# A change to a kernel

A Trainium2 kernel in Tile. Each change is traced through the code before it is run; then its result is given, and at the end why.

## The inputs

From the reference program:

~~~python
D_MODEL = 1024
BATCH = 1
SEQ = 2048
DEPTH = 1
GRID_W = 64
CTX_LEN = 256
N_MIXERS = 3
MIX_SHORTCONV = 0
MIX_HYENA = 1
MIX_ATTN = 2
CONV_W = 3
EPS = 1e-6
HY_ORDER = 2
HY_EMB = 33
HY_BANDS = (HY_EMB - 1) // 2
HY_FILTER_HIDDEN = 64
HY_FAST_DECAY = 0.3
HY_SLOW_DECAY = 1.5
HY_TARGET = 1e-2
HEAD_DIM = 128
N_Q_HEADS = D_MODEL // HEAD_DIM
N_KV_HEADS = 2
Q_PER_KV = N_Q_HEADS // N_KV_HEADS
AXIS_DIM = HEAD_DIM // 2
ROPE_THETA = 10000.0
Q_BLOCK = 128
N_EXPERTS = 16
EC_CAPACITY_FACTOR = 2
D_EXPERT = D_MODEL
kernel_name = "hybrid_conv_hyena_gqa_ec_moe_dit"
_drawn_inputs = setup_inputs
def setup_inputs(seed: int = 0) -> dict:
    key = jax.random.key(seed)
    ks = iter(jax.random.split(key, 40))
    D, F = D_MODEL, D_EXPERT
    nA, nB, nC = (len(_layers_of(k)) for k in range(N_MIXERS))
    QKV = (N_Q_HEADS + 2 * N_KV_HEADS) * HEAD_DIM
    def nrm(shape, s):
        return jax.random.normal(next(ks), shape, jnp.float32) * s
    return {
        "x": nrm((BATCH, SEQ, D), 1.0),
        "c": nrm((BATCH, D), 1.0),
        "ctx": nrm((BATCH, CTX_LEN, D), 1.0),
        "c_ctx": nrm((D,), 1.0),
        "ada_w": nrm((DEPTH, D, 6 * D), 0.5 * D ** -0.5),
        "ada_b": nrm((DEPTH, 6 * D), 0.01),
        "norm_g": 1.0 + nrm((DEPTH, 2, D), 0.02),
        "sc_w_in": nrm((nA, D, 3 * D), D ** -0.5),
        "sc_conv": nrm((nA, CONV_W, D), CONV_W ** -0.5),
        "sc_w_out": nrm((nA, D, D), D ** -0.5),
        "hy_w_in": nrm((nB, D, (HY_ORDER + 1) * D), D ** -0.5),
        "hy_conv": nrm((nB, CONV_W, (HY_ORDER + 1) * D), CONV_W ** -0.5),
        "hy_f_w1": nrm((nB, HY_EMB, HY_FILTER_HIDDEN), HY_EMB ** -0.5),
        "hy_f_b1": nrm((nB, HY_FILTER_HIDDEN), 0.02),
        "hy_f_w2": nrm((nB, HY_FILTER_HIDDEN, HY_FILTER_HIDDEN), HY_FILTER_HIDDEN ** -0.5),
        "hy_f_b2": nrm((nB, HY_FILTER_HIDDEN), 0.02),
        "hy_f_w3": nrm((nB, HY_FILTER_HIDDEN, 2 * HY_ORDER * D), HY_FILTER_HIDDEN ** -0.5),
        "hy_sin_freq": 1.0 + nrm((nB, HY_FILTER_HIDDEN), 0.02),
        "hy_skip": nrm((nB, HY_ORDER, D), 1.0),
        "hy_w_out": nrm((nB, D, D), D ** -0.5),
        "at_w_qkv": nrm((nC, D, QKV), D ** -0.5),
        "at_q_g": 1.0 + nrm((nC, HEAD_DIM), 0.02),
        "at_k_g": 1.0 + nrm((nC, HEAD_DIM), 0.02),
        "at_w_o": nrm((nC, N_Q_HEADS * HEAD_DIM, D), (N_Q_HEADS * HEAD_DIM) ** -0.5),
        "moe_router": nrm((DEPTH, D, N_EXPERTS), D ** -0.5),
        "moe_w_gate": nrm((DEPTH, N_EXPERTS, D, F), D ** -0.5),
        "moe_w_up": nrm((DEPTH, N_EXPERTS, D, F), D ** -0.5),
        "moe_w_down": nrm((DEPTH, N_EXPERTS, F, D), F ** -0.5),
    }
def setup_inputs(seed=0):
    import zlib
    import numpy as np
    out = dict(_drawn_inputs(seed))
    spreads = {}
    factors = {'ada_b': 3.664, 'norm_g': 4.03}
    for name, (base, spread) in spreads.items():
        noise = np.random.default_rng([zlib.crc32(name.encode()), seed]).standard_normal(out[name].shape)
        drawn = base * np.exp(spread * noise) if base else spread * noise
        out[name] = jnp.asarray(drawn.astype(out[name].dtype))
    for name, factor in factors.items():
        out[name] = (out[name] * factor).astype(out[name].dtype)
    return out
~~~

## The kernel

This version passes the check below. Parts that the changes do not touch are left out, as marked.

~~~python
from contextlib import ExitStack
import concourse.bass as bass
import concourse.tile as tile
from concourse import mybir
from concourse._compat import with_exitstack
F32 = mybir.dt.float32
F32R = mybir.dt.float32r
BF = mybir.dt.bfloat16
I32 = mybir.dt.int32
U16 = mybir.dt.uint16
AF = mybir.ActivationFunctionType
ALU = mybir.AluOpType
AX = mybir.AxisListType
PSUM = bass.MemoryType.PSUM
P = 128
D = 1024
L = 2048
E = 16
CAP = 256
KD = D // P
NB = L // P
NQ = 4
QT = L // NQ
EPS = 1e-6
LOW = 14
N_HI = 8
N_LO = 7
NF = 2
FEW = 21
LOW_FEW = 13
# ... lines 31 to 36 stand in the diff
def block_kernel(ctx: ExitStack, tc, x, c, ada_w, ada_b, norm_g, w_in, conv, w_out, router, wg, wu, wd, out):
    nc = tc.nc
    ctx.enter_context(tc.manual_schedule())
    consts = ctx.enter_context(tc.tile_pool(name="consts", bufs=1))
    wpool = ctx.enter_context(tc.tile_pool(name="weights", bufs=1))
    mm = ctx.enter_context(tc.tile_pool(name="mm", bufs=6, space=PSUM))
    tp = ctx.enter_context(tc.tile_pool(name="tp", bufs=2, space=PSUM))
    small = ctx.enter_context(tc.tile_pool(name="small", bufs=2))
    n_raw, n_split = 3, 8
# ... lines 46 to 51 stand in the diff
    nc.vector.tensor_scalar(identf, jp, 0.0, None, op0=ALU.is_equal)
    ones_f = consts.tile([P, P], F32, name="ones_f")
    nc.vector.memset(ones_f, 1.0)
    spacer = consts.tile([1, 1], F32, name="spacer")
    mhalf = consts.tile([P, 1], F32, name="mhalf")
    nc.gpsimd.memset(mhalf, -0.5)
    def row_cols(name, parts, eng=nc.sync):
        t = consts.tile([P, P], F32, name=name)
        nc.gpsimd.memset(t, 0.0)
        r = 0
        for src, offset, n in parts:
            eng.dma_start(t[r:r + n], dram(src, offset, [[P, n], [1, P]]))
            r += n
        return t, r
    def to_cols(name, t, r):
        pt = tp.tile([P, P], F32, name="prow", tag="tp")
        nc.tensor.transpose(pt, t, identf)
        cols = consts.tile([P, r], F32, name=name)
        nc.vector.tensor_copy(cols, pt[:, 0:r])
# ... lines 71 to 73 left out
    nc.scalar.activation(s_col, c_col, AF.Exp, scale=-1.0)
    nc.vector.tensor_scalar(s_col, s_col, 1.0, None, op0=ALU.add)
    nc.vector.reciprocal(s_col, s_col)
    nc.vector.tensor_mul(s_col, s_col, c_col)
    A1 = consts.tile([P, 8], F32, name="A1")
    sh1 = consts.tile([P, 8], F32, name="sh1")
    g2b = consts.tile([P, D], F32, name="g2b")
# ... lines 81 to 89 left out
    def constants(scratch):
        before = consts.tile([P, P], BF, name="before")
        nc.vector.tensor_scalar(before, jp, 0.0, None, op0=ALU.is_gt)
# ... lines 93 to 108 left out
        same, _ = group_of("same", 3, E - 1, [[1, E], [0, 8]])
        sameq, _ = group_of("sameq", 3, NF - 1, [[0, P // (8 * NF)], [1, NF], [0, 8]])
        rep, repf = group_of("rep", 5, 3, [[1, 4]])
        block, _ = group_of("block", 5, 3, [[1, 4], [0, 32]])
        tri = consts.tile([P, P], BF, name="tri")
        nc.vector.tensor_mul(tri, block.bitcast(F32), before)
        mult = consts.tile([P, 5], F32, name="mult")
        nc.gpsimd.iota(mult, pattern=[[4, 5]], base=1, channel_multiplier=0, allow_small_or_imprecise_dtypes=True)
        nc.vector.tensor_scalar(mult, mult, repf, None, op0=ALU.add)
        stepq = consts.tile([P, N_FEW[0] + N_FEW[1], 3], F32, name="stepq")
        biasq = consts.tile([P, N_FEW[0] + N_FEW[1], 2], F32, name="biasq")
        for i in range(N_FEW[0] + N_FEW[1]):
            lo = i >= N_FEW[0]
            unit = 1.0 if lo else float(1 << LOW_FEW)
            st = unit * float(FEW) ** (N_FEW[0] + lo * N_FEW[1] - 1 - i)
# ... lines 124 to 132 left out
        bias = consts.tile([P, N_HI + N_LO, 2], F32, name="bias")
        for i in range(N_HI + N_LO):
            st = (1 << LOW) * 4.0 ** (N_HI - 1 - i) if i < N_HI else 4.0 ** (N_HI + N_LO - 1 - i)
# ... lines 136 to 152 left out
    pieces, n_load, n_high, n_done = [], 6, 6, 6
    ws_of = {}
    def add_piece(src, offset, ap, shape):
        pieces.append((src, offset, ap, shape))
        return len(pieces) - 1
    raws, more = {}, []
    def depth():
        return n_raw + (2 if more else 0)
    load_by = [nc.sync]
    def load_piece(i):
        src, offset, ap, shape = pieces[i]
# ... lines 164 to 169 left out
        load_by[0].dma_start(t, dram(src, offset, ap))
        raws[i] = t
    load_end = [6]
    def load_to(i):
        nonlocal n_load
        while n_load <= min(i, len(pieces) - 1, load_end[0] - 1):
            load_piece(n_load)
            n_load += 1
    def split_high(i):
        nonlocal n_high
        while n_high <= min(i, len(pieces) - 1):
            load_to(n_high)
            t = wpool.tile([P, 2] + pieces[n_high][3], F32R, name="ws", tag="ws", bufs=n_split)
            nc.scalar.activation(t[:, 0], raws[n_high], AF.Copy)
            ws_of[n_high] = t
            n_high += 1
    def split_low(i, eng=None, part=0, n=1):
        nonlocal n_done
        split_high(i)
        t, raw = ws_of[i], raws[i]
        w = pieces[i][3][-1] // n
        s = slice(part * w, (part + 1) * w)
        (eng or nc.vector).tensor_sub(t[:, 1, ..., s], raw[..., s], t[:, 0, ..., s].bitcast(F32))
        if part == n - 1:
            raws.pop(i)
            n_done += 1
            load_to(i + depth())
    def split_to(i, eng=None):
        while n_done <= min(i, len(pieces) - 1):
# ... lines 199 to 208 stand in the diff
        for kk in range(KD // 2):
            for mm_ in (m if isinstance(m, tuple) else (m,)):
                w_moe[mm_, e, h, kk] = add_piece((wg, wu, wd)[mm_], (e * D + 2 * kk * P) * D + h * QT,
                                                 [[D, P], [P * D, 2], [1, QT]], [2, QT])
    for e in range(E + 1):
        for h in range(2):
            if e < E:
                add_moe((0, 1), e, h)
            if e:
                add_moe(2, e - 1, h)
    def rstd_of(src, junk, eng=None):
        ss = small.tile([P, 2], F32, name="ss", tag="ss", bufs=4)
        if eng:
            eng.scalar_tensor_tensor(junk, src, 1.0, src, op0=ALU.mult, op1=ALU.mult, accum_out=ss[:, 0:1])
        else:
            nc.scalar.activation(junk, src, AF.Square, accum_out=ss[:, 0:1])
        nc.gpsimd.tensor_scalar(ss[:, 1:2], ss[:, 0:1], 1.0 / D, EPS, op0=ALU.mult, op1=ALU.add)
        r = small.tile([P, 1], F32, name="rstd", tag="rstd", bufs=6)
        nc.gpsimd.tensor_tensor(r, ss[:, 1:2], mhalf, op=ALU.pow)
        return r
    def keys_of(tile_, pS, low):
        n = pS.shape[1]
# ... lines 231 to 237 left out
    def small_tile(name, bufs=2, n=1, dt=F32):
# ... lines 239 to 245 left out
    def search_few(scratch, keys, work):
# ... lines 247 to 249 left out
        for part in range(2):
# ... lines 251 to 256 left out
            for i in range(N_FEW[part]):
                it, last = first_it + i, i == N_FEW[part] - 1
                st = unit * float(FEW) ** (N_FEW[part] - 1 - i)
                cnt = small_tile("cntq", 2, 5)
                for j in (3, 4, 0, 1, 2):
                    hit = scratch(j, n)
                    if j < 3:
                        nc.vector.scalar_tensor_tensor(hit, key, neg, stepq[:, it, j:j + 1].to_broadcast([P, n]),
                                                       op0=ALU.add, op1=ALU.is_ge, accum_out=cnt[:, j:j + 1])
                    else:
                        with nc.allow_low_precision(reason="integers up to 256"):
                            nc.scalar.activation(hit, key, AF.Sign, bias=nb[:, j - 3:j - 2],
# ... lines 269 to 275 left out
                if not last:
                    nbase = small_tile("nbase", n=2)
                    nc.vector.tensor_scalar(nbase, biasq[:, it + 1], neg, None, op0=ALU.add)
# ... lines 279 to 281 left out
                if not last:
                    nb = small_tile("nb", n=2)
                    nc.vector.scalar_tensor_tensor(nb, hd[:, 20:21].to_broadcast([P, 2]), -st, nbase, op0=ALU.mult,
                                                   op1=ALU.add)
                nn = small_tile("neg", 4)
                nc.vector.tensor_scalar(nn, hd[:, 20:21], -st, neg, op0=ALU.mult, op1=ALU.add)
                neg = nn
            found.append(neg)
        return bits_of(*found)
    def spread(thr, pick_):
        pT = tp.tile([P, P], F32, name="pT", tag="tp")
        nc.tensor.transpose(pT, thr.to_broadcast([P, P]), identf)
# ... lines 294 to 320 stand in the diff
                nc.vector.tensor_scalar(t, t, r, None, op0=ALU.mult)
        pt_hl = {}
        def turn_x(q, k):
            pt = pt_hl[q, k] = tp.tile([P, QT], F32, name="pt", tag="tp")
            for b in range(4):
                nc.tensor.transpose(pt[:, b * P:(b + 1) * P], xq[q][b][:, k * P:(k + 1) * P], identf)
        def scale_x(q, k):
            pt, full = pt_hl.pop((q, k)), m2("full")
            t = hl[q, k] = hl_tile([P, 2, QT])
            nc.scalar.activation(t[:, 0], pt, AF.Identity, scale=A1[:, k:k + 1], bias=sh1[:, k:k + 1])
            nc.scalar.activation(full, pt, AF.Identity, scale=A1[:, k:k + 1], bias=sh1[:, k:k + 1])
            return full
        def low_x(q, k, full):
            nc.vector.tensor_sub(hl[q, k][:, 1], full, hl[q, k][:, 0].bitcast(F32))
        def to_hl(q, k):
            turn_x(q, k)
            low_x(q, k, scale_x(q, k))
        ada_t, ada_a = {}, {}
        groups = [(0, 2), (2, 2), (4, 2), (6, 2)]
        def load_ada_cols(g):
            k0, n = groups[g]
            ada_t[g] = []
            for r in range(0, KD, 2):
                t = hl_tile([P, 2, 2, n * P], F32)
                ada_t[g].append(t)
                for j in range(2):
                    nc.sync.dma_start(t[:, j], dram(ada_w, (r + j) * P * 6 * D + k0 * P,
                                                    [[6 * D, P], [D, 2], [1, n * P]]))
# ... lines 349 to 382 left out
        def in_mm(ps, q, W, k):
            t = hl[q, k]
            for m in range(3):
                wh, wl = W(k, m)
                nc.tensor.matmul(ps[m], wh, t[:, 0], start=(k == 0), stop=False)
                nc.tensor.matmul(ps[m], wl, t[:, 0], start=False, stop=False)
            for m in range(3):
                nc.tensor.matmul(ps[m], W(k, m)[0], t[:, 1], start=False, stop=(k == KD - 1))
        def in_out(ps, q, ct):
            pb, pc, pv = ps
            last = q == NQ - 1
            n = QT + 1 if last else QT
            cs = m2("cs")
            nc.scalar.activation(cs, pc, AF.Copy)
            u = m2("u", QT + 3)
            nc.gpsimd.tensor_copy(u[:, 0:2], carry[:, ct, 0:2])
            nc.vector.tensor_mul(u[:, 2:2 + QT], cs, pv)
            if last:
                nc.gpsimd.memset(u[:, QT + 2:QT + 3], 0.0)
            y = m2("y", QT + 1)
            nc.scalar.activation(y[:, 0:n], u[:, 1:1 + n], AF.Copy, scale=cw[1][:, ct:ct + 1])
            nc.vector.scalar_tensor_tensor(y[:, 0:n], u[:, 0:n], cw[0][:, ct:ct + 1], y[:, 0:n],
                                           op0=ALU.mult, op1=ALU.add)
            nc.vector.scalar_tensor_tensor(y[:, 0:n], u[:, 2:2 + n], cw[2][:, ct:ct + 1], y[:, 0:n],
                                           op0=ALU.mult, op1=ALU.add)
            nc.vector.tensor_mul(y[:, 1:n], y[:, 1:n], pb[:, 0:n - 1])
            t0 = q * QT
            if q:
                nc.gpsimd.tensor_mul(y[:, 0:1], y[:, 0:1], carry[:, ct, 2:3])
                nc.gpsimd.dma_start(vscr[:, ct, t0 - 1:t0 - 1 + n], y[:, 0:n])
            else:
                nc.gpsimd.dma_start(vscr[:, ct, 0:n - 1], y[:, 1:n])
            if not last:
                nc.gpsimd.tensor_copy(carry[:, ct, 0:2], u[:, QT:QT + 2])
# ... lines 417 to 428 stand in the diff
            else:
                nc.vector.scalar_tensor_tensor(ada_acc[g], t, s_col[:, k:k + 1], ada_acc[g], op0=ALU.mult, op1=ALU.add)
            if k == 0:
                bcast_load(dst, ada_b, g * D)
        def ada_end(g, dst):
            for h in range(2):
                pt = tp.tile([P, QT], F32, name="pt", tag="tp")
                nc.tensor.matmul(pt, ones_f, ada_acc[g][:, h * QT:(h + 1) * QT], start=True, stop=True)
                nc.vector.tensor_add(dst[:, h * QT:(h + 1) * QT], pt, dst[:, h * QT:(h + 1) * QT])
            if g == 4:
# ... lines 439 to 444 stand in the diff
        def W_chan(ps_, ct):
            if ps_ == 0 and ct < 2:
                return lambda k, m: tuple(w_pair[m, k // 4][:, j, k % 4, ct * P:(ct + 1) * P] for j in range(2))
            return lambda k, m: tuple(ws_of[w_chan[ps_, ct, m]][:, j, k] for j in range(2))
        def load_w(g):
            for m in range(3):
# ... lines 451 to 457 stand in the diff
            return w_pair[m, g // 2], w_raw[m, g // 2], slice(2 * (g % 2), 2 * (g % 2) + 2)
        def high_w(g, ms=range(3)):
            for m in ms:
                if g % 2 == 0:
                    w_pair[m, g // 2] = wpool.tile([P, 2, 4, 2 * P], F32R, name="ws", tag="ws", bufs=n_split)
                t, raw, s = part_w(g, m)
                nc.scalar.activation(t[:, 0, s], raw[:, s], AF.Copy)
# ... lines 465 to 467 left out
        def wake(n):
            t = mm.tile([P, QT], F32, name="pm", tag="mm")
            for i in range(n):
                nc.tensor.transpose(t[:, 0:P], xq[0][0][:, 0:P], identf)
        def mm_pair(i, k):
            in_mm(pair[i], 0, W_chan(0, i), k)
        load_x(0)
        load_ada_cols(0)
        load_w(0)
# ... lines 477 to 485 stand in the diff
        vcols = to_cols("v_col", vrow, nr)
        bsh_col, bsc_col, g0_col = vcols[:, 0:8], vcols[:, 8:16], vcols[:, 16:24]
        cw = [vcols[:, 24 + 8 * i:32 + 8 * i] for i in range(3)]
        A0 = consts.tile([P, 8], F32, name="A0")
        nc.vector.scalar_tensor_tensor(A0, bsc_col, 1.0, g0_col, op0=ALU.add, op1=ALU.mult)
        for r in range(3):
            ada_mm(0, ada_row(0, r), s_col[:, r:r + 1])
        turn_x(0, 0)
# ... lines 494 to 500 left out
        pair = [new_banks() for _ in range(2)]
        for g in range(4):
# ... lines 503 to 505 left out
            full = scale_x(0, k)
# ... lines 507 to 512 left out
            low_x(0, k, full)
            mm_pair(0, k)
            turn_x(0, k + 1)
            full = scale_x(0, k + 1)
            if more_g:
                ada_cols(g + 1, 1, 5)
            low_x(0, k + 1, full)
            mm_pair(1, k)
            if more_g:
                turn_x(0, k + 2)
# ... lines 523 to 529 stand in the diff
            if g < 2:
                load_ada_cols(g + 2)
                load_w(g + 2)
            if g == 1:
                load_x(1)
            if more_g:
                ada_sum(g + 1)
                low_w(g + 1, 0)
            else:
                in_out(pair[0], 0, 0)
                to_hl(1, 0)
            mm_pair(1, k + 1)
        to_hl(1, 1)
        to_hl(1, 2)
# ... lines 544 to 610 stand in the diff
            vl = hl_tile([P, KD, P])
# ... lines 612 to 617 stand in the diff
            w = ws_of[w_o[k]]
            for h in hs:
                if k == 0:
                    ps[h] = mm.tile([P, QT], F32, name="pm", tag="mm")
                nc.tensor.matmul(ps[h], vh[:, k], w[:, 0, half(h)], start=(k == 0), stop=False)
                nc.tensor.matmul(ps[h], vh[:, k], w[:, 1, half(h)], start=False, stop=False)
            for h in hs:
                nc.tensor.matmul(ps[h], vl[:, k], w[:, 0, half(h)], start=False, stop=(k == KD - 1))
        def out_res(tb, h, soon=None):
            if h == 0:
                u_of[tb] = b4("u")
                ss_of[tb] = small.tile([P, 4], F32, name="ss", tag="ss", bufs=4)
            xt, u, ss, s = xt_of[tb], u_of[tb], ss_of[tb], half(h)
            if soon:
                gA, xA = soon
                nc.vector.tensor_mul(u[:, s], ps_of[tb][h], gA)
                nc.vector.tensor_add(u[:, s], u[:, s], xA)
                router_t_high(tb, h)
                nc.vector.tensor_mul(gA, ps_of[tb][h], g1b[:, s])
                nc.vector.tensor_add(xt[:, s], gA, xt[:, s])
                nc.scalar.activation(junk[:, s], xt[:, s], AF.Square, accum_out=ss[:, h:h + 1])
                return
            nc.vector.tensor_mul(u[:, s], ps_of[tb][h], g1b[:, s])
            nc.vector.tensor_add(xt[:, s], u[:, s], xt[:, s])
            nc.scalar.activation(junk[:, s], xt[:, s], AF.Square, accum_out=ss[:, h:h + 1])
            nc.vector.tensor_mul(u[:, s], xt[:, s], A2b[:, s])
        def out_rms(tb):
            ss = ss_of.pop(tb)
# ... lines 646 to 654 left out
        def halves_out(tb, u, hs=slice(0, 2)):
# ... lines 656 to 665 left out
        def router_join(tb):
            tr = tr_of.pop(tb).rearrange("p (h k) t -> p h (k t)", h=2)
            full = hl_tile([P, KD, P], F32)
# ... lines 669 to 671 left out
            hi, lo = hT_[tb] = hl_tile([P, KD, P]), hl_tile([P, KD, P])
            nc.scalar.activation(hi, full, AF.Copy)
            return full
        def router_low(tb, full):
            hi, lo = hT_[tb]
            nc.vector.tensor_sub(lo, full, hi.bitcast(F32))
        u_last = []
        def out_h2(tb):
            xt, u = xt_of.pop(tb), u_of.pop(tb)
# ... lines 681 to 685 left out
        def router_t_high(tb, g):
# ... lines 687 to 689 left out
            pt = pt_of[tb, g] = tp.tile([P, 4, P], F32, name="pt", tag="tp")
# ... lines 691 to 699 left out
        def router_mm(tb, k0=0, k1=KD):
            if k0 == 0:
                pl_of[tb] = tp.tile([2 * E, P], F32, name="plt", tag="tp")
            pt = pl_of[tb]
# ... lines 704 to 737 left out
        def router_sum(tb):
            pl = tp.tile([P, E], F32, name="pl", tag="tp")
            nc.tensor.matmul(pl, pl_of[tb], fold[0:2 * E, 0], start=True, stop=True)
            pl_of[tb] = pl
        def router_sm(tb):
            pl = pl_of.pop(tb)
            sm = small.tile([P, 3], F32, name="sm", tag="sm", bufs=4)
            lg = small.tile([P, E], F32, name="lg", tag="lg", bufs=2)
            r = r_of.pop(tb)[1]
# ... lines 747 to 752 left out
            nc.scalar.activation(ex, lg, AF.Exp, bias=sm[:, 0:1], scale=-1.0, accum_out=sm[:, 1:2])
            nc.vector.reciprocal(sm[:, 2:3], sm[:, 1:2])
            a = affh[:, tb // 8, :, tb % 8]
            nc.vector.tensor_scalar(affq[:, :, tb // 8, :, tb % 8], ex[:, None, 0:NF].to_broadcast([P, 4, NF]),
                                    sm[:, 2:3], None, op0=ALU.mult)
            nc.vector.tensor_scalar(a, ex, sm[:, 2:3], None, op0=ALU.mult)
            ex_of[tb] = ex
        def router_gate(tb):
            a, ex = affh[:, tb // 8, :, tb % 8], ex_of.pop(tb)
            nc.gpsimd.tensor_copy(aux[:, :, tb, 2], a)
# ... lines 763 to 773 stand in the diff
            for g in range(2):
                pt = tp.tile([P, 4, P], F32, name="pt", tag="tp")
                for j in range(4):
                    nc.tensor.transpose(pt[:, j], sh2b[:, (4 * g + j) * P:(4 * g + j + 1) * P], identf)
                nc.scalar.activation(st[:, half(g)], pt.rearrange("p j t -> p (j t)"), AF.Copy)
            pl = tp.tile([P, E], F32, name="pl", tag="tp")
            for k in range(KD):
                nc.tensor.matmul(pl, st[:, k * P:(k + 1) * P], rt[:, k], start=(k == 0), stop=(k == KD - 1))
# ... lines 782 to 816 left out
        for tb in range(NB - 1):
# ... lines 818 to 828 left out
        tb = NB - 1
# ... lines 830 to 853 left out
        xt, u, r = xt_of[tb], u_of[tb], r_of_last[0]
        pS = tp.tile([P, P], F32, name="pS", tag="tp")
        nc.tensor.transpose(pS, affq.rearrange("p j h e c -> p (j h e c)"), identf)
        first = w_moe[0, 0, 0, 0]
# ... lines 858 to 871 left out
    route = ctx.enter_context(tc.tile_pool(name="route", bufs=1, reuse_waits="tile"))
    def search(key, base, unit, n):
        neg, nb = zero1, bias[:, base]
        for i in range(n):
            st = unit * 4.0 ** (n - 1 - i)
# ... lines 877 to 903 left out
    def slots(e0, n, T, name):
# ... lines 905 to 908 left out
        def blk(t):
# ... lines 910 to 913 left out
        rows = min(4, n) * 2 * NB
# ... lines 915 to 920 left out
        nc.vector.tensor_tensor(blk(slot), af, Tb, op=ALU.is_lt)
        yield
        prefix = tp.tile([P, n, 2, NB], F32, name="prefix", tag="tp")
        for g, t in enumerate(cols):
            o = prefix[:, 4 * g:4 * g + min(4, n)].rearrange("p e m b -> p (e m b)")
            nc.tensor.matmul(o, before, t, start=(g == 0), stop=False, skip_group_check=True)
            nc.tensor.matmul(o, count[:, g:g + 1].to_broadcast([rows, P]), tri[0:rows, 0:rows], start=False, stop=True,
                             skip_group_check=True)
# ... lines 929 to 941 left out
    for _ in slots(0, NF, T, "q"):
# ... lines 943 to 955 left out
    moe = ctx.enter_context(tc.tile_pool(name="moe", bufs=1, reuse_waits="tile"))
    out_rows = out.rearrange("b t d -> (b t) d")
    H = QT
# ... lines 959 to 992 left out
    def fetch(e, i, bank=None):
# ... lines 994 to 997 left out
        pt = (bank or tp).tile([P, 4, P], F32, name="pt", tag="mm" if bank else "tp")
# ... lines 999 to 1009 left out
    def join(e, s):
        tr = tr_of.pop((e, s)).rearrange("p (h k) t -> p h (k t)", h=2)
        full = moe.tile([P, KD * P], F32, name="full", tag="oh" if s else "xs", bufs=1 if s else 2)
# ... lines 1013 to 1016 left out
        hi, lo = (xT_of[e][:, i, :, s * P:(s + 1) * P] for i in range(2))
        nc.scalar.activation(hi, f, AF.Copy)
        nc.vector.tensor_sub(lo, f, hi.bitcast(F32))
    def gate_up(e, fh, between=lambda k: None):
# ... lines 1021 to 1023 left out
        ps = [[mm.tile([P, 2, CAP], F32, name="pm", tag="mm") for _ in range(2)] for _ in range(2)]
        for kk in range(KD // 2):
            for j in range(2):
# ... lines 1027 to 1032 left out
                for f in range(4):
                    c0 = slice(f * P, (f + 1) * P)
                    for m in range(2):
                        o = ps[m][f // 2][:, f % 2]
                        w = ws_of[w_moe[m, e, fh, kk]]
                        nc.tensor.matmul(o, w[:, 0, j, c0], xT[:, 0, k], start=(k == 0 and f % 2 == 0), stop=False,
                                         skip_group_check=True)
                        nc.tensor.matmul(o, w[:, 0, j, c0], xT[:, 1, k], start=False, stop=False,
                                         skip_group_check=True)
                        nc.tensor.matmul(o, w[:, 1, j, c0], xT[:, 0, k], start=False, stop=(k == KD - 1),
                                         skip_group_check=True)
# ... lines 1044 to 1060 left out
    def scatter_part(s, c0, n):
# ... lines 1062 to 1064 left out
        st = nc.gpsimd.indirect_dma_start(
# ... lines 1066 to 1081 left out
            o = mm.tile([P, CAP], F32, name="pm", tag="mm")
# ... lines 1083 to 1089 left out
    def down(e, dh, between=lambda kk: None):
        ps = [mm.tile([P, H], F32, name="pm", tag="mm") for _ in range(2)]
        def product(s, k):
            w, j, t = ws_of[w_moe[2, e, dh, k // 2]], k % 2, slice(s * P, (s + 1) * P)
            h, l = (hT_of[e][k // 4][:, i, k % 4, t] for i in range(2))
            nc.tensor.matmul(ps[s], h, w[:, 0, j], start=(k == 0), stop=False)
            nc.tensor.matmul(ps[s], h, w[:, 1, j], start=False, stop=False)
            nc.tensor.matmul(ps[s], l, w[:, 0, j], start=False, stop=(k == KD - 1))
# ... lines 1098 to 1119 left out
        if dh == 1:
            for s in range(2):
                if s:
                    nc.gpsimd.memset(spacer, 0.0)
                st = nc.gpsimd.indirect_dma_start(
# ... lines 1125 to 1178 left out
def kernel(**inputs):
# ... lines 1180 to 1184 left out
    for name in _INS:
        a = np.ascontiguousarray(inputs[name])
        arrays[f"in_{name}_dram"] = a
        args.append(nc.dram_tensor(f"in_{name}_dram", a.shape, mybir.dt.from_np(a.dtype), kind="ExternalInput").ap())
    args.append(nc.dram_tensor("out_0_dram", (1, L, D), F32, kind="ExternalOutput").ap())
# ... lines 1190 to 1193 left out
~~~

## The check

Each version is built for the chip and then run in the instruction-level simulator with its race detector on. The run must end, and the outputs must be finite and agree with the reference within bounds. A version can fail by a data race, a semaphore race, a deadlock, NaN or inf, wrong values, a read of memory that it has not written, or a refusal by the build. The simulator fills memory that was never written with NaN and refuses most reads of bytes that still belong to an earlier tile. Tile gives a tile its slot at its first write; tiles of one tag take their slots in the order in which the code first writes them, while other ready work may be reordered; a deadlock over slots is found when the kernel is built.

## Change 1, to the kernel above

~~~diff
--- before.py
+++ after.py
@@ -31,6 +31,8 @@
 N_FEW = (4, 3)
 N_DMA = NB - 3
 N_FOUR = N_DMA // 4 * 4
+N_GROUP = 7
+AHEAD = 4
 def dram(src, offset, ap):
     return bass.AP(tensor=src.tensor, offset=src.offset + offset, ap=ap)
 @with_exitstack
@@ -46,6 +48,8 @@
     vscr = tc.dram_tile([P, KD, L], F32, name="vscr")
     hscr = tc.dram_tile([L, D], F32, name="hscr")
     hhalf = tc.dram_tile([L, 2, D], U16, name="hhalf")
+    fscr = tc.dram_tile([N_GROUP, KD // 2, P, QT], F32, name="fscr")
+    rows = tc.dram_tile([3, D], F32, name="rows")
     jp = consts.tile([P, P], I32, name="jp")
     nc.gpsimd.iota(jp, pattern=[[1, P]], base=0, channel_multiplier=-1)
     identf = consts.tile([P, P], F32, name="identf")
@@ -199,10 +203,12 @@
             split_low(n_done, eng)
     r_of_last = []
     w_chan = {}
-    for ps_ in range(2):
-        for ct in range(KD):
-            for m in range(3):
-                w_chan[ps_, ct, m] = add_piece(w_in, m * D + ct * P, [[3 * D, P], [3 * D * P, KD], [1, P]], [KD, P])
+    units = []
+    for c in range(0, KD, 2):
+        units += [((0, c), (0, c + 1)), ((1, c), (2, c)), ((1, c + 1), (2, c + 1))]
+    for ps_, order in enumerate(([(m, ct) for ct in range(KD) for m in range(3)], [x for u in units for x in u])):
+        for m, ct in order:
+            w_chan[ps_, ct, m] = add_piece(w_in, m * D + ct * P, [[3 * D, P], [3 * D * P, KD], [1, P]], [KD, P])
     w_o = [add_piece(w_out, k * P * D, [[D, P], [1, D]], [D]) for k in range(KD)]
     w_moe = {}
     def add_moe(m, e, h):
@@ -294,27 +300,39 @@
         T = consts.tile([P, len(pick_)], F32, name=f"T{len(pick_)}")
         nc.vector.tensor_copy(T, pT[:, pick_[0]:pick_[-1] + 1:8])
         return T
-    with tc.tile_pool(name="mix", bufs=1) as mix:
+    with tc.tile_pool(name="mix", bufs=1) as mix, ExitStack() as ctx_mixd:
         def b4(name, shape=[P, D]):
-            return mix.tile(shape, F32, name=name, tag="b4", bufs=9)
+            return mix.tile(shape, F32, name=name, tag="b4", bufs=4)
+        def hl_tile(shape, dt=F32R, name="hl"):
+            return mix.tile(shape, dt, name=name, tag="hl", bufs=18)
+        def big_tile(shape, dt=F32R, name="ws"):
+            return wpool.tile(shape, dt, name=name, tag="ws", bufs=n_split)
+        chan = ExitStack()
+        cvp = chan.enter_context(tc.tile_pool(name="chan", bufs=1))
+        def wide(name, shape=[P, 2 * QT + 4], dt=F32):
+            return cvp.tile(shape, dt, name=name, tag="wide", bufs=6)
         def m2(name, n=QT, dt=F32):
-            return mix.tile([P, n], dt, name=name, tag="m2", bufs=5)
-        def hl_tile(shape, dt=F32R):
-            return mix.tile(shape, dt, name="hl", tag="hl", bufs=16)
-        junk = mix.tile([P, D], BF, name="junk")
+            return wide(name, [P, n], dt)
+        def junk_tile():
+            return m2("junk", D, BF)
         carry = mix.tile([P, KD, 3], F32, name="carry")
         mix.tile([P, 24], F32, name="mixpad")
         nc.gpsimd.memset(carry, 0.0)
         hl, xq = {}, {}
         def load_x(q, b0=0, b1=4):
             xq.setdefault(q, [])
+            pair_ = None
             for b in range(b0, b1):
-                t = b4("xt")
+                if q == 1:
+                    pair_ = big_tile([P, 2, D], F32, "xt") if b % 2 == 0 else pair_
+                    t = pair_[:, b % 2]
+                else:
+                    t = b4("xt")
                 nc.sync.dma_start(t, x[0, q * QT + b * P:q * QT + (b + 1) * P, :])
                 xq[q].append(t)
         def norm_x(q, b, eng=None, r=None):
             t = xq[q][b]
-            r = r or rstd_of(t, junk)
+            r = r or rstd_of(t, junk_tile())
             if eng is nc.scalar:
                 nc.scalar.activation(t, t, AF.Copy, scale=r)
             else:
@@ -417,12 +435,16 @@
                 nc.vector.tensor_copy(carry[:, ct, 2:3], pb[:, QT - 1:QT])
         def bcast_load(dst, src, off):
             nc.sync.dma_start(dst, dram(src, off, [[0, P], [1, D]]))
-        ada_acc, ada_in = {}, {}
+        ada_acc, ada_in, ada_dst = {}, {}, {}
         def ada_load(g, k):
             ada_in[g, k] = b4("aw")
             nc.sync.dma_start(ada_in[g, k], ada_w[0, k * P:(k + 1) * P, g * D:(g + 1) * D])
-        def ada_add(g, k, dst):
+        def ada_add(g, k, dst=None):
             t = ada_in.pop((g, k))
+            if dst is None:
+                if k == 0:
+                    ada_dst[g] = b4("dst")
+                dst = ada_dst[g]
             if k == 0:
                 ada_acc[g] = b4("acc")
                 nc.vector.tensor_scalar(ada_acc[g], t, s_col[:, 0:1], None, op0=ALU.mult)
@@ -439,6 +461,8 @@
                 gt = b4("gt")
                 bcast_load(gt, norm_g, D)
                 nc.vector.scalar_tensor_tensor(dst, dst, 1.0, gt, op0=ALU.add, op1=ALU.mult)
+            if g < 5:
+                nc.gpsimd.dma_start(rows[g - 2:g - 1], dst[0:1])
         def new_banks():
             return [mm.tile([P, QT], F32, name="pm", tag="mm") for _ in range(3)]
         w_pair, w_raw = {}, {}
@@ -451,7 +475,7 @@
                 if g == 0:
                     w_raw[m, 0] = wpool.tile([P, 4, 2 * P], F32, name="raw", tag="raw", bufs=n_raw)
                 elif g == 2:
-                    w_raw[m, 1] = hl_tile([P, 4, 2 * P], F32) if m else b4("rb", [P, 4, 2 * P])
+                    w_raw[m, 1] = hl_tile([P, 4, 2 * P], F32)
                 nc.sync.dma_start(w_raw[m, g // 2][:, 2 * (g % 2):2 * (g % 2) + 2],
                                   dram(w_in, 2 * g * P * 3 * D + m * D, [[3 * D, P], [3 * D * P, 2], [1, 2 * P]]))
         def part_w(g, m):
@@ -477,9 +501,9 @@
         load_ada_cols(1)
         load_w(1)
         vrow, nr = row_cols("v_row", [(ada_b, 0, 16), (norm_g, 0, 8), (conv, 0, 24)], nc.gpsimd)
-        rs = [rstd_of(xq[0][b], m2("sq", D, BF) if b % 2 else junk, nc.vector if b % 2 else None) for b in range(3)]
+        rs = [rstd_of(xq[0][b], junk_tile(), nc.vector if b % 2 else None) for b in range(3)]
         norm_x(0, 0, nc.scalar, rs[0])
-        rs.append(rstd_of(xq[0][3], m2("sq", D, BF), nc.vector))
+        rs.append(rstd_of(xq[0][3], junk_tile(), nc.vector))
         norm_x(0, 1, nc.scalar, rs[1])
         for b in range(2, 4):
             norm_x(0, b, None, rs[b])
@@ -523,7 +547,7 @@
                 high_w(g + 1)
                 ada_cols(g + 1, 5, KD)
             else:
-                rs = [rstd_of(xq[1][b], junk) for b in range(4)]
+                rs = [rstd_of(xq[1][b], junk_tile()) for b in range(4)]
                 for b in range(4):
                     norm_x(1, b, None, rs[b])
             mm_pair(0, k + 1)
@@ -544,67 +568,208 @@
         load_end[0] = len(pieces)
         load_to(n_done + n_raw - 1)
         pend = (pair[1], 0, 1)
-        g1b = b4("g1b")
-        A2b = sh2b = None
-        steps = [(ps_, ct, q) for ps_ in range(2) for ct in range(KD) for q in (2 * ps_, 2 * ps_ + 1)
-                 if ps_ or q or ct > 1]
-        todo = [(5, k) for k in range(KD)] + [(2, k) for k in range(KD)]
-        ada_ready, ada_fin = [], []
-        for i, (ps_, ct, q) in enumerate(steps):
+        T4, B11, T1, T2, B21, T3, B22 = range(N_GROUP)
+        group_of_k = {(2, 0): B11, (2, 1): B21, (3, 1): B22}
+        rows_F = {}
+        def full_x(q, k, dst):
+            pt = pt_hl.pop((q, k))
+            nc.scalar.activation(dst, pt, AF.Identity, scale=A1[:, k:k + 1], bias=sh1[:, k:k + 1])
+        def save_full(q, j):
+            t = hl_tile([P, 2, QT], F32, "fx")
+            for h in range(2):
+                turn_x(q, j + 4 * h)
+                full_x(q, j + 4 * h, t[:, h])
+            for h in range(2):
+                nc.gpsimd.dma_start(fscr[group_of_k[q, h], j], t[:, h])
+        def load_other(j):
+            rows_F[j] = hl_tile([P, 2, QT], F32, "fy")
+            for h in range(2):
+                nc.sync.dma_start(rows_F[j][:, h], fscr[(B11, B21)[h], j])
+        def save_sums(j):
+            lo = rows_F.pop(j)
+            hi = hl_tile([P, 2, QT], F32, "fx")
+            for h in range(2):
+                turn_x(3, j + 4 * h)
+                full_x(3, j + 4 * h, hi[:, h])
+            nc.gpsimd.dma_start(fscr[B22, j], hi[:, 1])
+            t = wide("tsum", [P, 2, QT])
+            nc.vector.tensor_sub(t[:, 0], hi[:, 0], lo[:, 0])
+            nc.gpsimd.dma_start(fscr[T1, j], t[:, 0])
+            nc.vector.tensor_sub(t[:, 1], hi[:, 1], t[:, 0])
+            nc.gpsimd.dma_start(fscr[T2, j], t[:, 1])
+            nc.vector.tensor_sub(hi[:, 0], hi[:, 1], hi[:, 0])
+            nc.gpsimd.dma_start(fscr[T3, j], hi[:, 0])
+            nc.vector.tensor_sub(lo[:, 1], lo[:, 1], t[:, 1])
+            nc.gpsimd.dma_start(fscr[T4, j], lo[:, 1])
+        grp, full_of = {}, {}
+        def load_full(g, i):
+            full_of[g, i] = b4("fu", [P, 2, QT])
+            nc.sync.dma_start(full_of[g, i], fscr[g, 2 * i:2 * i + 2].rearrange("j p t -> p j t"))
+        def split_full(g, i):
+            f = full_of.pop((g, i))
+            if g <= T2:
+                t = big_tile([P, 2, 2, QT], name="tg")
+                nc.scalar.activation(t[:, :, 0], f, AF.Copy)
+                nc.vector.tensor_sub(t[:, :, 1], f, t[:, :, 0].bitcast(F32))
+                for j in range(2):
+                    grp[g, 2 * i + j] = t[:, j]
+                return
+            for j in range(2):
+                t = grp[g, 2 * i + j] = hl_tile([P, 2, QT], name="tg")
+                nc.scalar.activation(t[:, 0], f[:, j], AF.Copy)
+                nc.vector.tensor_sub(t[:, 1], f[:, j], t[:, 0].bitcast(F32))
+        blk = {}
+        def raw_half(i, h):
+            return raws[i][:, 4 * h:4 * h + 4]
+        def piece_done(i):
+            nonlocal n_high, n_done
+            raws.pop(i)
+            n_high = n_done = i + 1
+            load_to(i + depth())
+        first_s = w_chan[1, 0, 0]
+        def make_block(n):
+            u, i = divmod(n, N_GROUP)
+            a, b = first_s + 2 * u, first_s + 2 * u + 1
+            t = blk[n] = hl_tile([P, 2, KD // 2, P], name="sb")
+            p, h = ((b, 1), (a, 0), (b, 1), (b, 1), (a, 1), (a, 0), (b, 0))[i]
+            full = raw_half(p, h)
+            if i == 2:
+                nc.vector.tensor_add(full, raw_half(b, 0), full)
+            elif i == 3:
+                nc.vector.tensor_sub(full, full, raw_half(a, 0))
+            elif i == 5:
+                nc.vector.tensor_sub(full, full, raw_half(b, 0))
+                nc.vector.tensor_sub(raw_half(b, 0), raw_half(a, 1), raw_half(b, 1))
+            nc.scalar.activation(t[:, 0], full, AF.Copy)
+            nc.vector.tensor_sub(t[:, 1], full, t[:, 0].bitcast(F32))
+            if i > 4:
+                piece_done(p)
+        def product(o, n, first):
+            t, g = blk.pop(n), n % N_GROUP
+            for j in range(KD // 2):
+                r = grp[g, j]
+                last = j == KD // 2 - 1
+                nc.tensor.matmul(o, t[:, 0, j], r[:, 0], start=(first and j == 0), stop=False, skip_group_check=True)
+                nc.tensor.matmul(o, t[:, 1, j], r[:, 0], start=False, stop=False, skip_group_check=True)
+                nc.tensor.matmul(o, t[:, 0, j], r[:, 1], start=False, stop=last, skip_group_check=True)
+        gates, later = {}, {}
+        def at(n, f):
+            later.setdefault(n, []).append(f)
+        def conv_start(ct, c, v):
+            o = v[:, 2:2 + 2 * QT]
+            nc.vector.tensor_mul(o, c[:, 2:2 + 2 * QT], o)
+            nc.gpsimd.tensor_copy(v[:, 0:2], carry[:, ct, 0:2])
+            nc.gpsimd.memset(v[:, 2 * QT + 2:2 * QT + 3], 0.0)
+            n = 2 * QT + 1
+            nc.scalar.activation(c[:, 0:n], v[:, 1:1 + n], AF.Copy, scale=cw[1][:, ct:ct + 1])
+        def conv_rest(ct, c, v):
+            n = 2 * QT + 1
+            nc.vector.scalar_tensor_tensor(c[:, 0:n], v[:, 0:n], cw[0][:, ct:ct + 1], c[:, 0:n],
+                                           op0=ALU.mult, op1=ALU.add)
+            nc.vector.scalar_tensor_tensor(c[:, 0:n], v[:, 2:2 + n], cw[2][:, ct:ct + 1], c[:, 0:n],
+                                           op0=ALU.mult, op1=ALU.add)
+        def conv_gate(ct, c):
+            n = 2 * QT + 1
+            nc.vector.tensor_mul(c[:, 1:n], c[:, 1:n], gates.pop(ct)[:, 2:2 + n - 1])
+            nc.gpsimd.tensor_mul(c[:, 0:1], c[:, 0:1], carry[:, ct, 2:3])
+            nc.gpsimd.dma_start(vscr[:, ct, L - n:L], c[:, 0:n])
+        def unit_step(u, i, st):
+            n = N_GROUP * u + i
+            if i in (0, 1, 2, 4):
+                st[i] = mm.tile([P, QT], F32, name="pm", tag="mm")
+            o = st[(0, 1, 2, 1, 4, 1, 2)[i]]
+            product(o, n, i in (0, 1, 2, 4))
+            if i == 1:
+                st["x"] = wide("cx")
+            if i == 2:
+                st["y"] = wide("cy")
+            x, y = st.get("x"), st.get("y")
+            q0, q1 = slice(2, 2 + QT), slice(2 + QT, 2 + 2 * QT)
+            if i in (1, 2, 3, 5):
+                dst = {1: (x, q0), 2: (y, q1), 3: (x, q1), 5: (y, q0)}[i]
+                nc.scalar.activation(dst[0][:, dst[1]], o, AF.Copy)
+            elif i == 4:
+                nc.vector.tensor_add(x[:, q0], x[:, q0], o)
+            elif i == 6:
+                nc.vector.tensor_add(y[:, q1], y[:, q1], y[:, q0])
+                nc.vector.tensor_add(y[:, q0], y[:, q0], st[0])
+                nc.vector.tensor_add(x[:, q1], x[:, q1], o)
+                (m, ct), (_, ct2) = units[u]
+                if m == 0:
+                    gates[ct], gates[ct2] = x, y
+                else:
+                    at(n + 1, lambda: conv_start(ct, x, y))
+                    at(n + 2, lambda: conv_rest(ct, x, y))
+                    at(n + 3, lambda: conv_gate(ct, x))
+        end_plain = w_chan[0, KD - 1, 2]
+        steps = [(ct, q) for ct in range(KD) for q in range(2) if q or ct > 1]
+        todo, ready = [(5, k) for k in range(KD)], []
+        x_step = 5
+        for i, (ct, q) in enumerate(steps):
             in_out(*pend)
             if i == 5:
                 for t in cnts:
                     nc.vector.tensor_copy(t, zero1.to_broadcast([P, 4]))
-            if (ps_, ct, q) == (1, 1, 2):
-                A2b, sh2b = b4("A2b"), b4("sh2b")
-                todo = [(4, k) for k in range(KD)] + [(3, k) for k in range(KD)]
-            dst = {2: g1b, 3: sh2b, 4: A2b, 5: g2b}
-            for g in ada_fin:
-                ada_end(g, dst[g])
-            for g, k in ada_ready:
-                ada_add(g, k, dst[g])
-            ada_fin = [g for g, k in ada_ready if k == KD - 1]
-            ada_ready, todo = todo[:2], todo[2:]
-            for g, k in ada_ready:
+            for g, k in ready:
+                ada_add(g, k, g2b)
+                if k == KD - 1:
+                    ada_end(g, g2b)
+            ready, todo = todo[:2], todo[2:]
+            for g, k in ready:
                 ada_load(g, k)
-            nxt = w_chan[ps_, ct, 2]
-            if ps_ == 0 or ct < KD - 1:
-                split_to(nxt + (1 if q % 2 == 0 else 3))
-            else:
-                split_to(nxt + (2 if q % 2 == 0 else 5))
-            if (ps_, ct) == (0, KD - 2):
-                load_x(2 + q)
-            if (ps_, ct, q) == (0, KD - 1, 0):
-                for b in range(4):
-                    norm_x(2, b)
+            nxt = w_chan[0, ct, 2]
+            split_to(min(end_plain, nxt + (1 if q % 2 == 0 else 3)))
+            if i in (x_step, x_step + 3):
+                load_x(2 if i == x_step else 3)
+            last_i = len(steps) - 1
             ps = new_banks()
             for k in range(KD):
-                in_mm(ps, q, W_chan(ps_, ct), k)
-                if (ps_, ct, q) == (0, 0, 1) and k + 3 < KD:
+                in_mm(ps, q, W_chan(0, ct), k)
+                if (ct, q) == (0, 1) and k + 3 < KD:
                     to_hl(1, k + 3)
-                if (ps_, ct, q) == (0, KD - 1, 1):
-                    to_hl(2, k)
-                    if k >= 4:
-                        norm_x(3, k - 4)
-                if (ps_, ct, q) == (1, 0, 2) and k:
-                    to_hl(3, k - 1)
-                    if k == KD - 1:
-                        to_hl(3, k)
+                if i in (x_step, x_step + 3) and k in (2, 3, 4, 5):
+                    norm_x(2 if i == x_step else 3, k - 2)
+                if i == x_step + 1 and k % 2 == 1:
+                    save_full(2, k // 2)
+                if i == x_step + 3 and k == 7:
+                    load_other(0)
+                if i in (x_step + 4, x_step + 5) and k in (1, 5):
+                    j = 2 * (i - x_step - 4) + k // 4
+                    save_sums(j)
+                    if j < 3:
+                        load_other(j + 1)
+                if i == last_i - 1 and k == 7:
+                    for s in range(4):
+                        load_full(s // 2, s % 2)
+                if i == last_i:
+                    if k in (1, 3, 5, 6):
+                        make_block((1, 3, 5, 6).index(k))
+                    if k in (1, 2, 4, 6, 7):
+                        s = (1, 2, 4, 6, 7).index(k)
+                        split_full(s // 2, s % 2)
+                        load_full((s + 4) // 2, s % 2)
             pend = (ps, q, ct)
             if i == 3:
                 before, ones_b, tri, slot_r, step, bias, need, zero1, cnts, aux, same, quick = constants(m2)
                 nc.sync.dma_start(rt, dram(router, 0, [[E, P], [E * P, KD], [1, E]]))
                 nc.scalar.activation(rts[:, :, 0], rt, AF.Copy)
                 nc.vector.tensor_sub(rts[:, :, 1], rt, rts[:, :, 0].bitcast(F32))
-        vb_of, xt_of, vs_of, u_of, ps_of, pl_of, hT_, ex_of, ss_of, r_of, pt_of = ({} for _ in range(11))
-        def half(h):
-            return slice(h * QT, (h + 1) * QT)
+        at(0, lambda: in_out(*pend))
+        for s in range(5, 2 * N_GROUP):
+            n = (0, 0, 1, 1, 2, 2, 3, 4, 4)[s - 5]
+            def refill(g=s // 2, i=s % 2):
+                split_full(g, i)
+                if 2 * g + i + 4 < 2 * N_GROUP:
+                    load_full((2 * g + i + 4) // 2, i)
+            at(n, refill)
+        todo = [(g, k) for g in (2, 3, 4) for k in range(KD)]
+        n_steps = N_GROUP * len(units)
+        ready, fin = [], []
+        st = {}
+        bc = {}
         def out_load(tb):
             vb_of[tb] = hl_tile([P, KD, P], F32)
             nc.sync.dma_start(vb_of[tb], vscr[:, :, tb * P:(tb + 1) * P])
-        def out_load_x(tb):
-            xt_of[tb] = b4("xt")
-            nc.sync.dma_start(xt_of[tb], x[0, tb * P:(tb + 1) * P, :])
         def out_split(tb):
             vb = vb_of.pop(tb)
             vh = hl_tile([P, KD, P])
@@ -612,6 +777,58 @@
             nc.scalar.activation(vh, vb, AF.Copy)
             nc.vector.tensor_sub(vl, vb, vh.bitcast(F32))
             vs_of[tb] = vh, vl
+        vb_of, vs_of = {}, {}
+        for n in range(n_steps):
+            u, i = divmod(n, N_GROUP)
+            if i == 0:
+                st = {}
+            if n + AHEAD < n_steps:
+                make_block(n + AHEAD)
+            for f in later.pop(n, []):
+                f()
+            if n >= 5 and n % 3 == 2:
+                for g in fin:
+                    ada_end(g, ada_dst[g])
+                fin = []
+                for g, k in ready:
+                    ada_add(g, k)
+                    if k == KD - 1:
+                        fin = [g]
+                ready, todo = todo[:1], todo[1:]
+                for g, k in ready:
+                    ada_load(g, k)
+            unit_step(u, i, st)
+            left = n_steps - 1 - n
+            if left < 5:
+                split_to(w_o[(1, 3, 5, 6, 7)[4 - left]])
+            if left == 4:
+                out_load(0)
+            if left == 2:
+                out_split(0)
+            if left == 1:
+                out_load(1)
+                for g, name in ((2, "g1b"), (4, "A2b"), (3, "sh2b")):
+                    bc[g] = b4(name)
+                    nc.sync.dma_start(bc[g], bass.AP(tensor=rows.tensor, offset=rows.offset + (g - 2) * D, ap=[[0, P], [1, D]]))
+        g1b, A2b, sh2b = bc[2], bc[4], bc[3]
+        for n in sorted(later):
+            for f in later[n]:
+                f()
+        chan.close()
+        mixd = ctx_mixd.enter_context(tc.tile_pool(name="mixd", bufs=1, reuse_waits="tile"))
+        def m2(name, n=QT, dt=F32):
+            return mixd.tile([P, n], dt, name=name, tag="m2", bufs=5)
+        def b4(name, shape=[P, D]):
+            if name == "xt":
+                return mixd.tile(shape, F32, name=name, tag="xt", bufs=3)
+            return hl_tile(shape, F32, name)
+        junk = mixd.tile([P, D], BF, name="junk")
+        xt_of, u_of, ps_of, pl_of, hT_, ex_of, ss_of, r_of, pt_of = ({} for _ in range(9))
+        def half(h):
+            return slice(h * QT, (h + 1) * QT)
+        def out_load_x(tb):
+            xt_of[tb] = b4("xt")
+            nc.sync.dma_start(xt_of[tb], x[0, tb * P:(tb + 1) * P, :])
         def out_mm(tb, k, hs=(0, 1)):
             ps = ps_of.setdefault(tb, {})
             vh, vl = vs_of[tb]
@@ -763,11 +980,6 @@
             for j in (3, 4):
                 nc.gpsimd.tensor_sub(ex, a if j == 3 else ex, aux[:, :, tb, j - 1])
                 nc.gpsimd.tensor_copy(aux[:, :, tb, j], ex)
-        out_load(0)
-        out_load(1)
-        out_split(0)
-        split_to(w_o[-1])
-        in_out(*pend)
         lshift = consts.tile([P, E], F32, name="lshift")
         def shift_logits():
             st = b4("st")
~~~

### Trace

1. Hunks in order.
- Constants `N_GROUP = 7`, `AHEAD = 4`.
- DRAM tiles `fscr` and `rows`.
- Pass-1 pieces reordered by `units`; the loop rebinds `c`.
- Pools: `b4` 9 to 4, `hl` 16 to 18, `m2` now tag `wide` (6 slots); x of quarter 1 goes into `ws`.
- `ada_dst`, and rows saved in `ada_end`.
- `w_raw` in `hl`; junk tiles in `wide`.
- Quarters 2 and 3 become a seven-product scheme over `fscr`, `grp`, `blk`.
- A new step loop, then `chan.close()`, `mixd`, and new `b4` and `m2`.
- The old `out_load`/`in_out(*pend)` block is removed.

2. Names. Does `for c in range(0, KD, 2)` break the input `c`? The code that forms `c_col` stands before it (left out in part), and `c_col` is already used above. No printed line reads `c` later. In `[x for u in units for x in u]` the comprehension has its own scope, so `x` in `load_x` is still the input. `unit_step` assigns only local `x`, `y`.

3. Piece order. Pass 0 gives index 3*ct+m, as before. Pass 1: unit 0 = pieces 24, 25 (m 0, ct 0 and 1); unit 1 = 26, 27 (m 1 and 2, ct 0); unit 11 = 46, 47. `a = first_s + 2 * u` matches. `w_o[0]` is 48.

4. Algebra. Let A11, A12 be piece a's halves and A21, A22 piece b's; B11, B21 are quarter 2 and B12, B22 quarter 3. `save_sums` writes T1 = B12-B11, T2 = B22-T1, T3 = B22-B12 and T4 = B21-T2.
Blocks: i=0 A22; i=1 A11; i=2 S1 = A21+A22; i=3 S2 = S1-A11; i=4 A12; i=5 S3 = A11-A21, then b's half 0 becomes A12-S2; i=6 uses that.
Banks: `st[1]` holds A11B11, then +S2T2, then +S3T3; `st[2]` holds S1T1, then +S4B22; `st[0]` holds A22T4; `st[4]` holds A12B21.
Evacuations: x[q0] = A11B11 + A12B21. y[q1] = S1T1 + U3. y[q0] = U3 + A22T4, with the negated T4 supplying the sign. x[q1] = U2 + S1T1 + S4B22. All four are the right blocks, and y[q1] reads y[q0] before that is changed.

5. PSUM rules. `start` is set only for i in (0,1,2,4) at j=0, each on its own full bank, so no other group's written bits are cleared. Products 3, 5, 6 accumulate with start=False after a read; the Trainium skill's PSUM page allows a synchronised mid-group read, and the reads are tracked tile accesses. Each vector instruction has one PSUM input. GpSimd touches only SBUF.

6. Convolution. Index 0 of v is token 1022. n = 1025; `v[:, 2:2 + n]` ends at index 1026, set by `memset(v[:, 2 * QT + 2:2 * QT + 3])`. Output 0 is token 1023, L-n = 1023. Carries were written in the q=1 `in_out`, where `not last` holds; for ct 7 that is the delayed `at(0, ...)` call, long before unit 11. Closures capture locals of one `unit_step` call. The last conv is put at 84, 85, 86 and drained by the `sorted(later)` loop.

7. Raw slots. The last plain `split_low(23)` loads to 26, so 24, 25, 26 fill three slots. `piece_done(a)` at i=5 loads a+3, `piece_done(b)` loads b+3: three live again. Block 83 is made at n=79 and sets n_done = 48 before `split_to(w_o[1])`. `make_block(0..3)` at the last plain step finds 24 and 25 present, because step 11 has split to 23.

8. `ws`, 8 slots of 8192 bytes. Start: three `w_pair`, two x pairs, three `w_pair`. Step 1 splits 6, 7, 8 while six `w_pair` live; the ninth tile waits on step 1's matmuls. Those matmuls need `hl[1, k]`, already produced, and banks freed by the earlier `in_out`, so PE runs on and no cycle forms. Last plain step: pieces 21-23 plus five `tg` = 8. Then s=5,6,7 take the last three. At n=79 two groups' four tiles are free for `w_o` 0,1; n=80 has six for four; n=81 eight for six; then 7 and 8.

9. `hl`, 18 slots. Plain phase: 16 activation tiles plus one `fx` and one `fy` = 18; `load_other(j + 1)` comes after `save_sums(j)` has read both. Last step: quarter-0 tiles are dead, so 8 + 4 blocks. Main loop: 12 group tiles + 5 blocks = 17. At n=79: 12 + 4 + `vb` = 17. At n=81: 8 + 2 + 3.

10. `b4`, 4 slots. g=5 work ends at i=4, `load_x(2)` at i=5, `load_x(3)` at i=8, dead after i=10. `load_full` keeps four outstanding; s=13 is split at n=4. From n=5: acc, dst, aw = 3. At a group change: old acc and dst, new aw, then `acc` takes the fourth and `dst` an old slot once `ada_end` has read it; `ada_end` precedes `ada_add`. Item 23 loads at n=74, adds at 77, ends at 80. The three broadcast tiles come at n=82.

11. `wide`: two gates, cx/cy of unit 1, cx/cy of unit 2 = 6. The next cx at n=22 follows the conv at n=16, which frees three.

12. Refill timing: group 3 needs s=6,7 by n=3, set at 0 and 1; group 4 needs 8,9, at 1 and 2; group 6 needs 12,13, at 4 with its use at 6.

13. Space. Before: 16*4096 + 9*4096 + 5*2060 + 2048 = 114748 bytes. After: 18*4096 + 4*4096 + 6*4112 = 114784. Growth is about 36 bytes before padding, a small one; the total cannot be formed. `mixd` takes 3*4096 + 5*2048 + 2048 = 24576 bytes, under the 24672 of `chan`.

14. DRAM. `fscr` and `vscr` are read by tile slices. `rows` is read by `bass.AP(tensor=rows.tensor, ...)`: could the write at n=80 be unordered with the read at n=82? The Trainium skill's DMA page says a queue does not order two DMAs, so a tracked wait is needed. The AP names the same tensor, and tracking goes by tensor access; the offsets are 0, 2D and D for g 2, 4 and 3, matching `rows[g - 2:g - 1]`. This remains a residual risk.

15. Tail. New `b4` puts u and st into `hl` (18 slots) and limits xt to 3. The schedule lines of that phase are left out, so the counts cannot be closed. Rounding grows by a small factor in half the tokens, with hi/lo splits kept; the top-256 choice could feel it.

16. Weighing: nothing printed fails. The riskiest new access is the `rows` readback, closed by `tensor=rows.tensor` naming the tracked tile; next are the unseen tail slots and rounding. The forecast is a pass.

Verdict before the run: it passes the check (chance of passing: 73 in 100).

### Result

The version passed the check. It also gave the right result on a Trainium2 chip.

## Why change 1 passed

A near version produced NaN or inf:

~~~text
NonfiniteError: rows_78 has 131072 nan elements, 100%
~~~

From that version to this one:

~~~diff
--- before.py
+++ after.py
@@ -787,5 +787,5 @@
             for f in later.pop(n, []):
                 f()
-            if n >= 7 and n % 3 == 0:
+            if n >= 5 and n % 3 == 2:
                 for g in fin:
                     ada_end(g, ada_dst[g])
~~~

The easiest place to break was the pacing of the three broadcast rows. `todo = [(g, k) for g in (2, 3, 4) for k in range(KD)]` holds 24 items. Each firing ends, adds, then loads one item, so the last item needs two more firings after its load, and the loop stops at n = 83.

With `n >= 5 and n % 3 == 2` the first load is at n = 5 and the 24th at 5 + 69 = 74. Its `ada_add` is at 77 and `ada_end(4, ...)` at 80. That call writes `rows[2:3]` through `nc.gpsimd.dma_start(rows[g - 2:g - 1], dst[0:1])`, before the readback is issued at `left == 1`, n = 82.

In the near version the first firing is n = 9. Load 24 falls at 78, its add at 81, and the end would need n = 84, which does not exist. Nothing after the loop drains `fin`, so `rows[2:3]` stays unwritten and the read for `A2b` returns the simulator's NaN fill. The message fits: 131072 = 128 × 1024, one broadcast of D to 128 partitions, 100% NaN. It names `rows_78` but not which read; `A2b` follows from the count.

The rule, that every item must reach `ada_end` before the readback, comes from the code; the NaN fill comes from the check's description.

The trace in hindsight. The deciding step is 10: "Item 23 loads at n=74, adds at 77, ends at 80", with the readback at n=82; the recount agrees. Step 16 ranks the readback's ordering first instead of this small margin.

Step 8 is false twice. "three `w_pair`, two x pairs, three `w_pair`": in the g = 1 trip the second three `w_pair` are made before `load_x(1)`, so it is six, then two. "the ninth tile waits": the x pairs are dead after step 0, so pieces 6 and 7 fit, and the eleventh tile, piece 8, waits. No cycle follows.

Step 14's "tracking goes by tensor access" was a guess; the race detector reported nothing. Step 15 rested on left-out lines. The pass settles its tail slots and rounding for this check's inputs.

To carry over. When a producer is paced by a condition inside a fixed-length loop and the result passes through DRAM, count the firings to the last item's final stage and compare that trip with both the loop's end and the trip of the readback.
